# A change to a kernel

A Trainium2 kernel in raw Bass. Each change is traced through the code before it is run; then its result is given, and at the end why.

## The inputs

From the reference program:

~~~python
D_MODEL = 1024
BATCH = 1
SEQ = 512
DEPTH = 2
GRID_W = 64
CTX_LEN = 256
HEAD_DIM = 64
MIX_HALF = D_MODEL // 2
N_MOD = 9
D_FF = ((8 * D_MODEL // 3 + 127) // 128) * 128
EPS = 1e-6
ROPE_THETA = 10000.0
NEG = -1e30
N_EVEN = (DEPTH + 1) // 2
N_ODD = DEPTH // 2
A_HEADS = MIX_HALF // HEAD_DIM
A_KV_HEADS = A_HEADS // 4
WINDOW = 128
A_BLOCK = 128
A_W = A_HEADS * HEAD_DIM
A_KV = A_KV_HEADS * HEAD_DIM
B_GROUPS = MIX_HALF // HEAD_DIM
B_CHUNK = 128
B_W = B_GROUPS * HEAD_DIM
EVEN_SPLIT = [A_W, A_W + A_KV, A_W + 2 * A_KV, A_W + 2 * A_KV + B_W]
EVEN_IN = A_W + 2 * A_KV + 2 * B_W
EVEN_MIX = A_W + B_W
POOL_WINDOWS = (2, 4, 8, 16)
C_GROUPS = len(POOL_WINDOWS)
C_W = MIX_HALF
C_GROUP_W = C_W // C_GROUPS
D_HEADS = MIX_HALF // HEAD_DIM
D_W = D_HEADS * HEAD_DIM
NA_ROWS = 8
NA_COLS = 16
ODD_SPLIT = [C_W, C_W + D_W, C_W + 2 * D_W]
ODD_IN = C_W + 3 * D_W
ODD_MIX = C_W + D_W
DEPTH_2 = 1
HEAD_DIM_2 = 128
DN_HEADS = D_MODEL // 256
CONV_WIDTH = 4
CHUNK = 64
def setup_inputs(seed=0):
    out = dict(first_inputs(seed))
    for name, value in second_inputs(seed + 1).items():
        if name != "x":
            out[name + "_2"] = value
    return out
def setup_inputs(seed=0):
    import zlib
    import numpy as np
    out = dict(_drawn_inputs(seed))
    spreads = {}
    factors = {'ctx': 2.836,
     'a_q_gain': 8.0,
     'a_k_gain': 8.0,
     'a_sink': 8.0,
     'b_v_gain': 7.67,
     'b_bias': 3.44,
     'c_scale': 2.851,
     'd_q_gain': 8.0,
     'd_k_gain': 8.0,
     'd_rpb': 8.0,
     'norm_w_2': 5.685,
     'dn_dt_bias_2': 8.0,
     'dn_norm_w_2': 8.0,
     'q_norm_w_2': 8.0,
     'k_norm_w_2': 8.0}
    for name, (base, spread) in spreads.items():
        noise = np.random.default_rng([zlib.crc32(name.encode()), seed]).standard_normal(out[name].shape)
        drawn = base * np.exp(spread * noise) if base else spread * noise
        out[name] = jnp.asarray(drawn.astype(out[name].dtype))
    for name, factor in factors.items():
        out[name] = (out[name] * factor).astype(out[name].dtype)
    return out
~~~

## The kernel

This version passes the check below. Parts that the changes do not touch are left out, as marked.

~~~python
import concourse.bass as bass
from concourse import mybir
import math
import numpy as np
from contextlib import ExitStack
P = 128
D = 1024
KD = D // P
TX, TC = 512, 256
T = TX + TC
TZ = T + 2
ZROW = T + 64
# ... lines 13 to 115 left out
def build(nc, t):
# ... lines 117 to 123 left out
    with ctx:
# ... lines 125 to 155 left out
        ident = small("ident", [P])
# ... lines 157 to 172 left out
        rsum = small("rsum", [4])
        esink = small("esink", [4])
        rinv = small("rinv", [4])
# ... lines 176 to 178 left out
        psum = ctx.enter_context(nc.psum_tensor("psum", [P, 4096], f32))
# ... lines 180 to 483 left out
        def zcol(a):
            at = TC + a * P if a < TX // P else a * P - TX
            return slice(at, at + P)
# ... lines 487 to 539 left out
        def split_hi(act, n, i=0):
# ... lines 541 to 552 left out
            nc.scalar.activation(hi_of(n, i), x, ACT.Copy).then_inc(w_hi, 1)
# ... lines 554 to 615 left out
        def act_tiles(act, stage, use=None):
# ... lines 617 to 728 left out
        def shift_cols(k, c):
            layer, kind = NORM_SHIFT[k]
            return (slice(c, c + 4), mod[:, layer, kind, c:c + 4, :])
        def shifts_before(k, c):
            return 2 * NTH_OPERAND[k] + c // 4 + 1
        def operand_hi(act, k, c):
            if c % 4 == 0 and k in NORM_SHIFT:
                act.wait_ge(mod_done, MOD_OF_NORM[k] + (2 if k == 0 and c else 0))
                to, m = shift_cols(k, c)
                nc.scalar.activation(zh[:, to, SHIFT:TZ], m, ACT.Copy).then_inc(shift_hi, 1)
            for g, s, e, a in norm_parts(k):
                last = nc.scalar.activation(zh[:, c, a:a + e - s], h[:, c, s:e], ACT.Copy, scale=norm_scale(k)(c, g))
# ... lines 741 to 769 left out
        def z_forms(act, k, c):
# ... lines 771 to 773 left out
            nc.scalar.activation(raw_form[:, second, 0:HF], h[:, c, P:TX], ACT.Copy, scale=scale(c, 0))
            nc.scalar.activation(raw_form[:, first, TC:HF], h[:, c, 0:P], ACT.Copy, scale=scale(c, 0))
            nc.scalar.activation(raw_form[:, first, 0:TC], h[:, c, TX:T], ACT.Copy, scale=scale(c, 1)).then_inc(z_in, 1)
# ... lines 777 to 798 left out
        def z_hi(act, k, m):
            x, z = forms(m)
            act.wait_ge(z_made, 16 * FORM_NORMS[k] + made_at(k, m, 4))
            nc.scalar.activation(z[:, UNITS:2 * UNITS], x[:, 0:UNITS], ACT.Copy).then_inc(n_hi, 1)
# ... lines 803 to 807 left out
        def z_group_hi(act, k, g):
# ... lines 809 to 811 left out
            nc.scalar.activation(z[:, UNITS + a:UNITS + b], x[:, a:b], ACT.Copy).then_inc(n_hi, 1)
# ... lines 813 to 842 left out
        def norm_sums(pe, k):
            if k == 0:
                pe.wait_ge(x_sq, 6)
                for a in range(T // P):
                    to = NPS[k] + zcol(a).start
                    last = nc.tensor.matmul(psum[:, to:to + P], ssx[:, a:a + 1].to_broadcast([P, P]), ident[:],
# ... lines 849 to 885 left out
        def unnormed_hi(act, c):
            scale = norm_scale(5)(c, 0)
            if c == 0:
                act.wait_ge(mod_done, MOD_OF_NORM[5])
                layer, kind = NORM_SHIFT[5]
                nc.scalar.activation(zuh[:, :, TX:TX + 2], mod[:, layer, kind, :, 0:1].to_broadcast([P, KD, 2]), ACT.Copy).then_inc(shift_hi, 1)
            nc.scalar.activation(zuh[:, c, 0:TX], h[:, c, 0:TX], ACT.Copy, scale=scale).then_inc(n_hi, 1)
        def unnormed_lo(dve, c):
            scale = norm_scale(5)(c, 0)
            if c == 0:
                dve.wait_ge(shift_hi, shifts_before(5, 0))
                layer, kind = NORM_SHIFT[5]
                nc.vector.tensor_tensor(zul[:, :, TX:TX + 2], mod[:, layer, kind, :, 0:1].to_broadcast([P, KD, 2]), zuh[:, :, TX:TX + 2],
# ... lines 899 to 985 left out
        def formed_act(act, f, up, pairs):
            for k, n in enumerate(up.n):
# ... lines 988 to 995 left out
                def copy(to, step, read, read_first, at=0):
# ... lines 997 to 1001 left out
                    nc.scalar.activation(to[:], to_copy, ACT.Copy).then_inc(snapped, 1)
# ... lines 1003 to 1031 left out
                nc.scalar.activation(fhidh[:, k, HF:T], fup[:, 1, 0:HF], ACT.Copy).then_inc(f_silu, 1)
# ... lines 1033 to 1036 left out
                nc.scalar.activation(fhidh[:, k, 0:HF], fup[:, 0, 0:HF], ACT.Copy).then_inc(hid_hi, 1)
                if f == FORMED[0] and k == 1 and pairs == f * NJ:
                    c_rows_act(act, 1)
        def formed_dve(dve, f, up, pairs):
            late = []
            for k, n in enumerate(up.n):
# ... lines 1043 to 1059 left out
                def hidden_lo(k, jj, half):
                    at = slice(half * HF, half * HF + HF)
# ... lines 1062 to 1125 left out
                for part, col in ((slice(0, TC), HF + 1), (slice(TC, HF), HF)):
# ... lines 1127 to 1228 left out
        def ffn_dve(dve, f):
            k, layer, s = NORM_OF_FFN[f], f // 2, 2 * (f % 2)
            tok = ffn_parts(f)[0][0].tokens
            for up, down, pairs in ffn_parts(f):
                def hidden(n, j):
# ... lines 1234 to 1246 left out
                    elif f < 3:
# ... lines 1248 to 1257 left out
                        for g, _, _, a in up.parts:
                            part = slice(a, a + (TX, TC)[g])
# ... lines 1260 to 1285 left out
        def bc(ap, shape):
            return ap.unsqueeze(2).to_broadcast(shape)
        def mid(ap, n):
            return ap.unsqueeze(1).to_broadcast([P, n, ap.shape[-1]])
        chain = {}
        def link(eng, name, ins):
            chain[name] = chain.get(name, 0) + 1
            ins.then_inc(S(name + "_chain"), 1)
            eng.wait_ge(S(name + "_chain"), chain[name])
# ... lines 1295 to 1297 left out
        first_loads = [(csc, "csc"), (ident, "c_ident")]
# ... lines 1299 to 1317 left out
        def mod_rows(dve, j):
# ... lines 1319 to 1334 left out
            if i == 3:
                dve.wait_ge(mod_read, j + 1)
                m = mod[:, layer, kind, c:c + 4, 0:both]
                mod_finish(dve, layer, kind, slice(c, c + 4), both, nc.vector.tensor_tensor(
# ... lines 1339 to 1369 left out
        def ada_sums(act, b):
# ... lines 1371 to 1374 left out
            nc.scalar.activation(adarow[:, b % 2, :], psum[:, at:at + 512], ACT.Copy).then_inc(ada_row, 1)
        def ada_mod(dve, b):
            layer, col = ADA_ORDER[b]
            kind, c = col // 2, slice(4 * (col % 2), 4 * (col % 2) + 4)
# ... lines 1379 to 1393 left out
        def start_pe(pe):
            pe.wait_ge(first_in, 16 * len(first_loads))
            for a in range(6):
# ... lines 1397 to 1399 left out
                for c in range(KD):
                    last = nc.tensor.transpose(psum[:, a % 2 * 1024 + c * P:a % 2 * 1024 + (c + 1) * P],
                                               xin[:, a, c * P:(c + 1) * P], ident[:])
# ... lines 1403 to 1415 left out
        def start_act(act):
            act.wait_ge(first_in, 16 * len(first_loads))
            nc.scalar.activation(scc[:, :, 0:2], csc[:], ACT.Silu).then_inc(silu_c, 1)
            for a in (0, 2, 4):
# ... lines 1420 to 1424 left out
                nc.scalar.activation(*x_copy(a), ACT.Copy).then_inc(x_cp[0], 1)
# ... lines 1426 to 1465 left out
        def token_sums(c, squares, pick):
            for g in range(4):
                r = slice(32 * g, 32 * g + 32)
# ... lines 1469 to 1475 left out
        class Group:
# ... lines 1477 to 1485 left out
            def factors(self, it, a):
                return self.rr[:, 0, it.at + a:it.at + a + 1].to_broadcast([P, P])
# ... lines 1488 to 1503 left out
        def head_spread(pe, gr, i):
# ... lines 1505 to 1508 left out
            for a in range(it.tokens // P):
                last = nc.tensor.matmul(spread_at(gr, it)[:, a * P:(a + 1) * P], gr.factors(it, a), ident[:],
# ... lines 1511 to 1538 left out
        def head_reciprocals(dve, gr):
            dve.wait_ge(hn_sd, gr.number + 1)
            nc.vector.reciprocal(gr.rr[:, 0, 0:gr.total], gr.rr[:, 0, 0:gr.total]).then_inc(hn_r, 1)
# ... lines 1542 to 1560 left out
        at_qk, at_s, at_e, at_p, at_t, at_pc, at_pv, at_o = [S("att_" + x) for x in
            ("scores", "scores_read", "exp", "probs", "transposed", "probs_t", "pv", "out")]
        O0, PT0 = 3072, 2048
        class Unit:
# ... lines 1565 to 1568 left out
            def probs(self, c, w):
                return self.s[:, self.i % 2, c:c + w]
# ... lines 1571 to 1581 left out
        def att_pe(pe, name, fill):
            us = units[name]
            for i in range(len(us) + 2):
# ... lines 1585 to 1591 left out
                if 1 <= i < len(us) + 1:
                    u = us[i - 1]
                    pe.wait_ge(at_p, u.u + 1)
                    if u.i >= 1:
                        pe.wait_ge(at_pc, u.u)
                    for j in range(len(u.vals)):
                        last = nc.tensor.transpose(psum[:, PT0 + j * P:PT0 + (j + 1) * P],
                                                   u.probs(j * P, P), ident[:])
                    last.then_inc(at_t, 1)
                if i > 1:
                    u = us[i - 2]
                    pe.wait_ge(at_pc, u.u + 1)
                    if u.i >= 1:
                        pe.wait_ge(at_o, u.u)
# ... lines 1606 to 1610 left out
        def att_act(act, name, fill):
            us = units[name]
            for i in range(len(us) + 2):
                if 1 <= i < len(us) + 1:
                    u = us[i - 1]
                    act.wait_ge(at_t, u.u + 1)
                    if u.i >= 2:
                        act.wait_ge(at_pv, u.u - 1)
                    nc.scalar.activation(u.pt[:, u.u % 2, 0:len(u.vals) * P],
                                         psum[:, PT0:PT0 + len(u.vals) * P], ACT.Copy).then_inc(at_pc, 1)
                if i < len(us):
                    u = us[i]
                    w, k = len(u.vals) * P, u.u % 4
                    act.wait_ge(at_s, u.u + 1)
                    nc.scalar.activation(u.probs(0, w), u.probs(0, w), ACT.Exp, bias=nmx[:, k:k + 1],
                                         accum_out=rsum[:, k:k + 1]).then_inc(at_e, 1)
                fill(att_fills(name)[i])
        def att_dve(dve, name, fill, settle):
            us = units[name]
            def scale_scores(u):
                w, k = len(u.vals) * P, u.u % 4
                dve.wait_ge(at_qk, u.u + 1)
                if u.i > 1:
                    dve.wait_ge(at_t, u.u - 1)
                for c, cw, m, scale in u.segs:
                    ins = nc.vector.scalar_tensor_tensor(u.probs(c, cw), u.scores(c, cw), scale, m,
                                                         ALU.mult, ALU.add)
                link(dve, "dve", ins)
                link(dve, "dve", nc.vector.reduce_max(nmx[:, k:k + 1], u.probs(0, w), AX.X))
                nc.vector.tensor_scalar(nmx[:, k:k + 1], nmx[:, k:k + 1], -1.0, None, ALU.mult).then_inc(at_s, 1)
            def divide(u):
                w, k = len(u.vals) * P, u.u % 4
                dve.wait_ge(at_e, u.u + 1)
                link(dve, "dve", nc.vector.reciprocal(rinv[:, k:k + 1], rsum[:, k:k + 1]))
                nc.vector.tensor_scalar(u.probs(0, w), u.probs(0, w), rinv[:, k:k + 1], None,
                                        ALU.mult).then_inc(at_p, 1)
            for i in range(len(us) + 2):
                settle()
                if i < len(us):
                    scale_scores(us[i])
                fill(att_fills(name)[i])
                if i < len(us):
                    divide(us[i])
                if i > 1:
                    u = us[i - 2]
                    dve.wait_ge(at_pv, u.u + 1)
                    nc.vector.tensor_copy(u.out, u.output()).then_inc(at_o, 1)
        ev_loaded, ev_mask_in = consts, S("masks_loaded")
        EV_IN = 16 * len(const_loads) + 48
        EQ, EU, EO = ST["ev_qkv"], ST["ev_uv"], ST["ev_out"]
        e_sq, e_sum, e_root, e_r, e_spr, e_kn, e_rot, e_part, e_rope = [S("ev_" + x) for x in
            ("sq", "sum", "root", "r", "spread", "k_normed", "rotated", "rot_parts", "roped")]
        e_perm, v_tr, v_cp, v_sq, v_sum, v_gained = [S(x) for x in
# ... lines 1664 to 1674 stand in the diff
            def __init__(self, *stages):
                self.units = [(s, k, q) for s in stages for k in range(s.tiles) for q in range(s.chunks)]
                self.at, self.late = 0, []
            def take(self, count, within=False):
                part = self.units[self.at:self.at + count]
                if within:
                    part = [u for u in part if u[:2] == part[0][:2]]
                self.at += len(part)
                return part
            def left(self):
                return self.at < len(self.units)
            def finished(self):
                late, self.late = self.late, []
                return late
        def even_pool(pool):
            pool.wait_ge(tile_done, done(EQ.n[0] - 1))
            pool.dma_start(ropea[:], t["c_ropea"]).then_inc(ev_loaded, 16)
            pool.dma_start(wst[:], t["wst"]).then_inc(ev_loaded, 16)
            pool.dma_start(bbias[:], t["bbias"]).then_inc(ev_loaded, 16)
            pool.wait_ge(n_sum, 2)
            pool.dma_start(ev_mask[:], t["c_ev_mask"]).then_inc(ev_mask_in, 16)
            for i, u in enumerate(EUNITS):
                if i < 4:
                    pool.wait_ge(eq_hi, EQ_HI)
                else:
                    pool.wait_ge(at_pc, i - 3)
                nc.gpsimd.tensor_tensor(u.place[u.beside], u.query, u.place[u.r], ALU.subtract).then_inc(zq_lo, 1)
        class EvenUnit:
            def __init__(self, u, hd, n):
                self.u, self.hd, self.n = u, hd, n
                r = self.r = slice(hd % 2 * 64, hd % 2 * 64 + 64)
                self.beside = slice(64 - r.start, 128 - r.start)
                g, s = hd // 4, slice(n * P, (n + 1) * P)
                self.place = zq[:, hd % 2 * 2 + n % 2, :]
                lo, hi = (max(n - 1, 0), min(n + 1, 3)) if n < 4 else (0, -1)
                self.local = (hi - lo + 1) * P
                self.keys = [((kh[:, g, TX:T], kl[:, g, TX:T]), 256, 256)]
                if self.local:
                    near = slice(lo * P, (hi + 1) * P)
                    self.keys.append(((kh[:, g, near], kl[:, g, near]), 512, self.local))
                self.own_s = 1024 if u < SECOND_S or u % 2 else 0
                self.masks, self.mask_pe = None, []
                if u >= SECOND_S:
                    self.mask_pe = [(512, 0)] * (0 < n < 4) + [(512 + (n > 0) * P + P, P)] * (n < 3)
                elif n in (1, 2):
                    self.masks = (self.scores(512, 3 * P).rearrange("p (a k) -> p a k", a=3)[:, 0:3:2, :],
                                  ev_mask[:].rearrange("p (a k) -> p a k", a=2))
                elif n < 4:
                    self.masks = (self.scores(512 + (n == 0) * P, P), ev_mask[:, (n == 0) * P:(n == 0) * P + P])
                tiles = [4, 5] + list(range(lo, hi + 1))
                self.vals = [vdup[:, x, g, hd % 2, :] for x in tiles]
                self.c0, self.w, self.k = 256, len(tiles) * P, u % 4
                self.factor = 12 + 12 * (hd // 2) + 2 * n + hd % 2
                self.query, self.pair_out = ev[r, QROW + hd // 2, s], ev[:, QROW + hd // 2, s]
            def scores(self, c, w):
                return psum[:, self.own_s + c:self.own_s + c + w]
            def probs(self):
                return ev_s[:, self.u % 2, 0:self.w]
        SECOND_S = 32
        EUNITS = [EvenUnit(12 * m + 2 * n + j, 2 * m + j, n) for m in range(4) for n in range(6) for j in range(2)]
        NE = total["u"] = len(EUNITS)
# ... lines 1736 to 1748 left out
        def item_sums(pe, row, at, pick, sem, sq):
            for a in range(6):
                c = E_SUM + at + a * pick.shape[-1]
                last = token_sums(c, sq[:, a * P:(a + 1) * P], pick)
            last.then_inc(sem, 1)
        def qk_sums(pe, i):
            pe.wait_ge(e_sq, i + 1)
# ... lines 1756 to 1766 left out
        def qk_square(act, i):
# ... lines 1768 to 1771 left out
            nc.scalar.activation(esq[:, i % 2], ev[:, row, :], ACT.Square).then_inc(e_sq, 1)
        def qk_root(act, i):
            act.wait_ge(e_sum, i + 1)
            if i < 2:
                nc.scalar.activation(er[:, 6 * i:6 * i + 6], psum[:, E_SUM + 6 * i:E_SUM + 6 * i + 6], ACT.Sqrt,
                                     bias=eps_c[:, 0:1], scale=1.0 / 64).then_inc(e_root, 1)
            else:
                c = 12 * i - 12
                nc.scalar.activation(er[:, c:c + 12], psum[:, E_SUM + c:E_SUM + c + 12], ACT.Sqrt,
                                     bias=eps_c[:, 2:3], scale=1.0).then_inc(e_root, 1)
        def qk_factor(dve, i):
            dve.wait_ge(e_root, i + 1)
            if i < 2:
                nc.vector.reciprocal(er[:, 6 * i:6 * i + 6], er[:, 6 * i:6 * i + 6]).then_inc(e_r, 1)
            else:
                c = 12 * i - 12
                link(dve, "dve", nc.vector.reciprocal(er[:, c:c + 12], er[:, c:c + 12]))
                nc.vector.tensor_scalar(er[:, 48 + c:60 + c], er[:, c:c + 12], -1.0, None, ALU.mult).then_inc(e_r, 1)
        def k_spread(pe, i):
            pe.wait_ge(e_r, i + 1)
            if i:
                pe.wait_ge(e_kn, i)
            for a in range(6):
                last = nc.tensor.matmul(psum[:, E_SPR + a * P:E_SPR + (a + 1) * P],
                                        er[:, 6 * i + a:6 * i + a + 1].to_broadcast([P, P]), ident[:],
                                        start=True, stop=True)
            last.then_inc(e_spr, 1)
        def k_norm(dve, i):
            dve.wait_ge(e_spr, i + 1)
            nc.vector.scalar_tensor_tensor(ev[:, KROW + i, :], ev[:, KROW + i, :], cols[:, AK:AK + 1],
                                           psum[:, E_SPR:E_SPR + T], ALU.mult, ALU.mult).then_inc(e_kn, 1)
        ROTATIONS = [QROW, KROW, KROW + 1, QROW + 1, QROW + 2, QROW + 3]
        def rotate(pe, j):
            row = ROTATIONS[j]
            if row < 2:
                pe.wait_ge(e_kn, row + 1)
# ... lines 1808 to 1811 left out
            else:
                pe.wait_ge(e_perm, 1)
            nc.tensor.matmul(psum[:, E_ROT:E_ROT + TX], perm_a[:] if row < 2 else permqe[:], ev[:, row, 0:TX],
                             start=True, stop=True).then_inc(e_rot, 1)
        def rope(dve, j):
# ... lines 1817 to 1822 left out
            nc.vector.tensor_tensor(epart[:], psum[:, E_ROT:E_ROT + TX], sin, ALU.mult).then_inc(e_part, 1)
# ... lines 1824 to 1839 left out
        def beside_act(act, run, i, count):
# ... lines 1841 to 1862 left out
            if i in VV_GAIN:
                k = VV_GAIN[i]
                nc.scalar.activation(row(k), row(k), ACT.Copy, scale=cols[:, BV + k:BV + k + 1]).then_inc(v_gained, 1)
            if i == VV_ROOT:
                act.wait_ge(v_sum, 4)
                nc.scalar.activation(vr[:], psum[:, E_SUM + 64:E_SUM + 112], ACT.Sqrt,
                                     bias=eps_c[:, 0:1], scale=1.0 / 64).then_inc(e_root, 1)
        def beside_dve(dve, run, i, count):
# ... lines 1871 to 1886 left out
            if i == VV_ROOT + 1:
                dve.wait_ge(e_root, 7)
                link(dve, "dve", nc.vector.reciprocal(vr[:], vr[:]))
                nc.vector.tensor_scalar(vr[:], vr[:], 0.5, None, ALU.mult).then_inc(e_r, 1)
        def vv_rows_pe(pe, a):
# ... lines 1892 to 1895 left out
            for m in range(4):
                last = nc.tensor.transpose(psum[:, E_MIX + m * P:E_MIX + (m + 1) * P],
                                           ev[:, VVROW + m, a * P:(a + 1) * P], ident[:])
            last.then_inc(vv_tr, 1)
        def vv_rows_dve(dve, a):
# ... lines 1901 to 1904 left out
            nc.vector.tensor_tensor(by_head(vvt[:, a, :]), by_head(psum[:, E_MIX:E_MIX + 512]),
                                    r.unsqueeze(3).to_broadcast([P, 4, 2, 64]), ALU.mult).then_inc(vv_cp, 1)
        def mix_pe(pe, s):
# ... lines 1908 to 1912 left out
            for i in range(2):
                m = first + i
                for g in range(2):
                    r, c = slice(64 * g, 64 * g + 64), E_MIX + i * P
# ... lines 1917 to 1919 left out
        def mix_dve(dve, s):
            a, first = s % 6, s // 6 * 2
            mix = psum[:, E_MIX:E_MIX + 256].rearrange("p (m n) -> p m n", m=2)
# ... lines 1923 to 1927 left out
        def cat_hi(act, j):
# ... lines 1929 to 1931 left out
            else:
                act.wait_ge(at_o, 12 * (c - 4) + 12)
            for s, e, to in CAT_PARTS:
                last = nc.scalar.activation(zh[:, c, to:to + e - s], ev[:, row, s:e], ACT.Copy)
# ... lines 1936 to 1943 left out
        def even_pe(pe):
            def border(k):
                if k == 2:
                    qk_sums(pe, 0)
                if k == 3:
                    qk_sums(pe, 1)
                if k == 4:
                    k_spread(pe, 0)
                    rotate(pe, 0)
                if k == 5:
                    qk_sums(pe, 2)
            products(pe, EQ, zh, zl, **beside_first(pe, 1), then=border)
            run = Along(EU)
            for turn in range(EV_TURNS):
                if turn == 0:
                    k_spread(pe, 1)
                    rotate(pe, 1)
                    qk_sums(pe, 3)
                if turn == 1:
                    pe.wait_ge(e_kn, 2)
                    for a in range(6):
                        last = nc.tensor.transpose(psum[:, E_VT + a * P:E_VT + (a + 1) * P],
                                                   ev[:, VROW, a * P:(a + 1) * P], ident[:])
                    last.then_inc(v_tr, 1)
                    rotate(pe, 2)
                    qk_sums(pe, 4)
                if turn == 2:
                    rotate(pe, 3)
                    qk_sums(pe, 5)
                if turn == 3:
                    rotate(pe, 4)
                if turn == 4:
                    rotate(pe, 5)
                chunks_pe(pe, run, 3)
            pe.wait_ge(v_cp, 1)
            pe.wait_ge(ek_lo, EK_LO + 1)
            pe.wait_ge(drained, all_drained(EQ))
            pe.wait_ge(ev_mask_in, 16)
            def score(i):
                u = EUNITS[i]
                pe.wait_ge(zq_lo, i + 1)
                if u.hd == 4:
                    pe.wait_ge(ek_lo, EK_LO + 2)
                if i == SECOND_S:
                    pe.wait_ge(drained, all_drained(EU))
                elif i:
                    pe.wait_ge(at_e, i if i < SECOND_S else i - 1)
                for (k_hi, k_lo), c, w in u.keys:
                    masks = u.mask_pe if c == 512 else []
                    nc.tensor.matmul(u.scores(c, w), u.place, k_hi, start=True, stop=False)
                    last = nc.tensor.matmul(u.scores(c, w), u.place, k_lo, start=False, stop=not masks)
                    for at, m in masks:
                        last = nc.tensor.matmul(u.scores(at, P), ident[:], ev_mask[:, m:m + P], start=False,
                                                stop=(at, m) == masks[-1])
# ... lines 1998 to 2004 stand in the diff
                    last = nc.tensor.transpose(psum[:, E_PT + j * P:E_PT + (j + 1) * P],
                                               u.probs()[:, j * P:(j + 1) * P], ident[:])
                last.then_inc(at_t, 1)
            def values(i):
                pair = EUNITS[i:i + 2]
                pe.wait_ge(at_pc, i + 2)
                if i >= 2:
                    pe.wait_ge(at_o, i)
                tiles = len(pair[0].vals)
                for j in range(tiles):
                    for u in pair:
# ... lines 2016 to 2021 stand in the diff
                chunks_pe(pe, run, chunks_at(i))
                if i in VV_SUM:
                    vv_sums(pe, VV_SUM[i])
                if i >= 3 and i % 2:
                    values(i - 3)
                if i >= 1:
                    transposes(i - 1)
                if i in VV_STEPS:
                    vv_rows_pe(pe, VV_STEPS[i])
            score(SECOND_S + 1)
            for i in range(SECOND_S + 1, NE + 2):
                if i + 1 < NE:
                    score(i + 1)
                if i % 2:
                    values(i - 3)
                if i <= NE:
                    transposes(i - 1)
                if i in MIX_STEPS:
                    mix_pe(pe, MIX_STEPS[i])
            def chunk_there(q):
                pe.wait_ge(ev_cat_lo, CAT_CHUNKS.index(q) + 1)
            products(pe, EO, zh, zl, ready=chunk_there)
        def even_act(act):
            def along(n, k):
                if k == 0:
                    norm_logs(act, 1)
                    norm_roots(act, 1)
                if k in (3, 4, 6):
                    qk_root(act, {3: 0, 4: 1, 6: 2}[k])
                if k != 2:
                    qk_square(act, k if k < 2 else k - 1)
            act_tiles(act, EQ, along)
            run = Along(EU)
            def query_hi(i):
                u = EUNITS[i]
                return nc.scalar.activation(u.place[u.r], u.query, ACT.Copy)
            for turn in range(EV_TURNS):
                if turn < 3:
                    qk_root(act, turn + 3)
                beside_act(act, run, turn - EV_TURNS, 3)
                if turn in (2, 3):
                    act.wait_ge(e_rope, turn)
                    nc.scalar.activation(kh[:, turn - 2, :], ev[:, KROW + turn - 2, :], ACT.Copy).then_inc(ek_hi, 1)
                if turn == 3:
                    for i in range(4):
                        last = query_hi(i)
                    last.then_inc(eq_hi, 1)
            for i in range(NE + 2):
                if i < NE:
                    u = EUNITS[i]
                    act.wait_ge(at_s, i + 1)
                    nc.scalar.activation(u.probs(), u.scores(u.c0, u.w), ACT.Exp, bias=nmx[:, u.k:u.k + 1],
                                         scale=er[:, u.factor:u.factor + 1],
                                         accum_out=rsum[:, u.k:u.k + 1]).then_inc(at_e, 1)
                    nc.scalar.activation(esink[:, u.k:u.k + 1], cols[:, SINK + u.hd:SINK + u.hd + 1], ACT.Exp,
                                         bias=nmx[:, u.k:u.k + 1]).then_inc(at_sink, 1)
                if 1 <= i < NE - 3:
                    act.wait_ge(at_qk, i)
                    query_hi(i + 3)
                if 1 <= i <= NE:
                    u = EUNITS[i - 1]
                    act.wait_ge(at_t, i)
                    if i >= 3:
# ... lines 2085 to 2093 stand in the diff
            cat_hi(act, 7)
            form_act(act, 2, EO)
        def even_dve(dve):
            def along(n, k):
                if k == 2:
                    dve.wait_ge(n_r, 2)
                    nc.vector.tensor_scalar(permqe[:], perm_a[:], cols[:, AQ:AQ + 1], None, ALU.mult).then_inc(e_perm, 1)
                    link(dve, "dve", nc.vector.tensor_scalar(nsinks[:], cols[:, SINK:SINK + 8], -1.0, None, ALU.mult))
                if k in (3, 4):
                    qk_factor(dve, k - 3)
                if k == 5:
                    k_norm(dve, 0)
                    rope(dve, 0)
                if k == 6:
                    qk_factor(dve, 2)
            drain_to(dve, EQ, ev, norm=1, then=along)
            def maximum(i):
                u = EUNITS[i]
                m = nmx[:, u.k:u.k + 1]
                dve.wait_ge(at_qk, i + 1)
                if u.masks:
                    link(dve, "dve", nc.vector.tensor_tensor(u.masks[0], u.masks[0], u.masks[1], ALU.add))
                link(dve, "dve", nc.vector.reduce_max(m, u.scores(u.c0, u.w), AX.X))
                nc.vector.tensor_scalar(m, m, er[:, 48 + u.factor:49 + u.factor], nsinks[:, u.hd:u.hd + 1],
                                        ALU.mult, ALU.min).then_inc(at_s, 1)
            run = Along(EU)
            for turn in range(EV_TURNS):
                if turn == 0:
                    k_norm(dve, 1)
                rope(dve, turn + 1)
                if turn == 1:
                    dve.wait_ge(v_tr, 1)
                    for d in range(2):
                        last = nc.vector.tensor_copy(vdup[:, :, :, d, :], psum[:, E_VT:E_VT + T]
                                                     .rearrange("p (a g d) -> p a g d", a=6, g=2))
                    last.then_inc(v_cp, 1)
                if 1 <= turn <= 3:
                    qk_factor(dve, turn + 2)
                if turn == EV_TURNS - 1:
                    dve.wait_ge(e_r, 6)
                    dve.wait_ge(ev_mask_in, 16)
                    maximum(0)
                beside_dve(dve, run, turn - EV_TURNS, 3)
                if turn >= 3:
# ... lines 2138 to 2162 stand in the diff
            dve.wait_ge(mod_done, 12)
            form_dve(dve, 2, EO, lambda c, g: mod[:, 0, 5, c, g:g + 1])
        OX, OKV0, OKV, OO = ST["od_in_x"], ST["od_in_kv0"], ST["od_in_kv"], ST["od_out"]
        od_loaded, OD_IN = consts, EV_IN + 32
        nb_in = [S("nb_or_swa_loaded0"), S("nb_or_swa_loaded1")]
        q_padded = S("odd_query_padded")
        pool_in, pool_mm, pool_cp = S("pooled"), S("pool_sum"), S("pool_copied")
        o_sq, o_sum, o_factors, o_rep, o_spr, o_kn, o_vals, o_cat_hi, o_cat_lo = [S("odd_" + x) for x in
            ("sq", "sum", "factors", "repeated", "spread", "k_normed", "values_turned", "cat_hi", "cat_lo")]
        O_S, O_PT, O_AUX, O_OUT = (2048, 512), 2560, 3072, (3584, 1536)
        POOL_AT = (2048, 2560, 3584, 2048)
        GW, GH = 64, 8
        def rows_first(ap):
            return ap.rearrange("p (r c) -> p r c", c=GW)
        def columns_first(ap):
            return ap.rearrange("p (c r) -> p r c", r=GH)
        def query_tile(ap, n):
            return ap[:, n * P:(n + 1) * P]
        OD_BEFORE = (2, 1, 1, 1, 1)
        OD_CHUNKS = [2] * 18 + [1] * 6
        class OddUnit:
            def __init__(self, i):
                self.i, self.u, self.hd, self.n = i, total["u"] + i, i // 4, i % 4
                self.pair = i >= len(OD_CHUNKS) + 2
                self.second = i > len(OD_CHUNKS) + 2
                self.m, self.k = self.hd // 2, self.u % 4
                self.r = slice(self.hd % 2 * 64, self.hd % 2 * 64 + 64)
                k = okv[:, self.m, :]
                if self.n < 3:
                    at, self.bias = self.n * P, nbias[:, self.hd % 2, 0:512]
                    self.keys = [(k[:, at:at + 256], 0, 256), (k[:, TX:T], 256, 256)]
                    tiles = (self.n, self.n + 1, 4, 5)
                else:
                    self.bias = nbias[:, self.hd % 2, 256:768]
                    self.keys = [(k[:, TX:T], 0, 256), (k[:, 0:P], 256, P), (k[:, 3 * P:TX], 256 + P, P)]
                    tiles = (4, 5, 0, 3)
                v = self.m * P + self.r.start
                self.vals = [ovt[:, a, v:v + 64] for a in tiles]
                self.half = slice(64 * (i % 2), 64 * (i % 2) + 64)
                self.query = query_tile(ox[:, self.m if self.hd % 2 else 4 + self.m, :], self.n)
                if self.n < 3:
                    self.out = [(0, 64 + self.n * P, P)]
                else:
                    self.out = [(0, 448, 64), (64, 0, 64)]
                self.scale = orr[:, 8 * self.m + 2 * self.n + self.hd % 2:8 * self.m + 2 * self.n + self.hd % 2 + 1]
            def scores(self):
                at = O_S[self.pair and self.i % 2]
                return psum[:, at:at + 512]
            def probs(self):
                return od_s[:, self.i % 3, :]
            def sums(self):
                at = O_OUT[self.pair and self.i // 2 % 2]
# ... lines 2215 to 2266 left out
        def pool_copy(act, g):
            act.wait_ge(pool_mm, g + 1)
            nc.scalar.activation(h[:, 2 * g:2 * g + 2, TX:T], psum[:, POOL_AT[g]:POOL_AT[g] + TX]
                                 .rearrange("p (a n) -> p a n", a=2), ACT.Copy,
# ... lines 2271 to 2307 left out
        def od_reciprocal(dve, k):
            dve.wait_ge(o_factors, roots(k))
            nc.vector.reciprocal(od_factors(k), od_factors(k)).then_inc(o_factors, 1)
        def k_repeat(act, m):
            act.wait_ge(o_factors, factors(m + 1))
            nc.scalar.activation(osq[:, m % 2, :].rearrange("p (n d) -> p n d", n=12),
                                 od_factors(m + 1).unsqueeze(2).to_broadcast([P, 12, 64]),
                                 ACT.Copy).then_inc(o_rep, 1)
        SPANS = ((0, 4), (4, 6))
        def odd_spread(pe, m, part):
# ... lines 2318 to 2321 left out
            for a in range(first, end):
                c = O_AUX + (a - first) * P
                last = nc.tensor.matmul(psum[:, c:c + P], osq[:, m % 2, a * P:(a + 1) * P], ident[:],
# ... lines 2325 to 2332 left out
        def v_turn(pe, m, part):
# ... lines 2334 to 2339 left out
            for a in range(first, end):
                c = O_AUX + (a - first) * P
                last = nc.tensor.transpose(psum[:, c:c + P], okv[:, 4 + m, a * P:(a + 1) * P], ident[:])
            last.then_inc(o_vals, 1)
        def v_copy(act, m, part):
            act.wait_ge(o_vals, turned(m, part))
            first, end = SPANS[part]
            nc.scalar.activation(ovt[:, first:end, m * P:(m + 1) * P], psum[:, O_AUX:O_AUX + (end - first) * P]
                                 .rearrange("p (a n) -> p a n", n=P), ACT.Copy).then_inc(o_vals, 1)
# ... lines 2349 to 2360 left out
        def odd_cat_hi(act, c):
# ... lines 2362 to 2365 left out
            else:
                act.wait_ge(at_o, OU0 + 8 * (c - 4) + 8)
            x, like = cat_source(c)
            nc.scalar.activation(like(zh[:, c, TC:T]), x, ACT.Copy).then_inc(o_cat_hi, 1)
# ... lines 2370 to 2373 left out
        def odd_pe(pe):
# ... lines 2375 to 2417 left out
            def transposes(i):
                u = OUNITS[i]
                pe.wait_ge(at_p, u.u + 1)
                if i:
                    pe.wait_ge(at_pc, u.u)
                for j in range(4):
                    last = nc.tensor.transpose(psum[:, O_PT + j * P:O_PT + (j + 1) * P],
                                               u.probs()[:, j * P:(j + 1) * P], ident[:])
                last.then_inc(at_t, 1)
            def values(i):
# ... lines 2428 to 2431 left out
                if i:
                    pe.wait_ge(at_o, pair[0].u - 2 * pair[0].second)
# ... lines 2434 to 2472 left out
        def odd_act(act):
# ... lines 2474 to 2497 left out
            for i in range(NO + 3):
                if i < NO:
                    u = OUNITS[i]
                    act.wait_ge(at_s, u.u + 1)
                    nc.scalar.activation(u.probs(), u.probs(), ACT.Exp, bias=nmx[:, u.k:u.k + 1],
                                         accum_out=rsum[:, u.k:u.k + 1]).then_inc(at_e, 1)
                beside_splits(act, run, od_chunks(i), hi_beside)
                if 2 <= i < NO + 2:
# ... lines 2506 to 2509 left out
                    nc.scalar.activation(od_pt[:, i % 2, :], psum[:, O_PT:O_PT + 512], ACT.Copy).then_inc(at_pc, 1)
                if i >= 4 and i % 2 == 0:
                    act.wait_ge(at_pv, OU0 + i - 2)
                    for u in OUNITS[i - 4:i - 2]:
                        for c, to, w in u.out:
                            ins = nc.scalar.activation(ox[u.r, 4 + u.m, to:to + w], u.sums()[:, c:c + w], ACT.Copy)
                    ins.then_inc(at_o, 2)
# ... lines 2517 to 2545 left out
        def odd_dve(dve):
# ... lines 2547 to 2603 left out
            def scale_scores(u):
# ... lines 2605 to 2610 left out
                link(dve, "dve", nc.vector.scalar_tensor_tensor(u.probs(), u.scores(), u.scale, u.bias,
                                                                ALU.mult, ALU.add))
                link(dve, "dve", nc.vector.reduce_max(m, u.probs(), AX.X))
                nc.vector.tensor_scalar(m, m, -1.0, None, ALU.mult).then_inc(at_s, 1)
            def divide(u):
                r = slice(u.k, u.k + 1)
                dve.wait_ge(at_e, u.u + 1)
                link(dve, "dve", nc.vector.reciprocal(rinv[:, r], rsum[:, r]))
                nc.vector.tensor_scalar(u.probs(), u.probs(), rinv[:, r], None, ALU.mult).then_inc(at_p, 1)
            for i in range(NO + 3):
                if i < NO:
                    scale_scores(OUNITS[i])
                if 1 <= i <= NO:
                    divide(OUNITS[i - 1])
# ... lines 2625 to 2721 left out
        def bank(b, n=512):
# ... lines 2723 to 2734 left out
        C = slice(0, 64)
        CHUNKS = (slice(0, 64), slice(64, 128))
# ... lines 2737 to 2754 left out
        def dn_head_pe(pe, a):
            w, buf = waiter(pe), dnbs[a % 2]
            tok = slice(4 + a * P, 4 + (a + 1) * P)
# ... lines 2758 to 2762 left out
            for hd in range(4):
                for r in CHUNKS:
                    nc.tensor.matmul(bank4(BET)[r, hd, 64:128], buf["xx"][:, hd, C], CUM[:, r], start=True, stop=True)
                for r in CHUNKS:
                    last = nc.tensor.matmul(bank4(BET)[r, hd, C], buf["uc"][:, hd, C], ident[:, r],
# ... lines 2768 to 2780 left out
            for hd in range(4):
                nc.tensor.transpose(bank4(KT)[:, hd], dn[:, 4 + hd, tok], ident[:])
                last = nc.tensor.transpose(bank4(VT)[:, hd], dn[:, 8 + hd, tok], ident[:])
            last.then_inc(dp.sem, 1)
        def dn_invert_pe(pe, pair):
            w = waiter(pe)
            for a in pair:
# ... lines 2788 to 2790 left out
                for hd in range(4):
                    for r in CHUNKS:
                        last = nc.tensor.matmul(bank4(ROW + a % 2)[r, hd, C], dnbs[a % 2]["uu"][r, hd, C], ident[r, r],
# ... lines 2794 to 2836 left out
        def dn_state_pe(pe, pair, fill):
# ... lines 2838 to 2854 left out
            def update(a, half):
                w(dd, f"v{half}", a)
                r = slice(64 * half, 64 * half + 64)
# ... lines 2858 to 2861 left out
            def output(a):
                buf = dnbs[a % 2]
                for hd in range(4):
                    o = bank4(TB[a % 2])[:, hd]
                    nc.tensor.matmul(o, buf["vn"][:, hd], buf["at_"][:, hd], start=True, stop=False)
                    for half in range(2):
                        c = slice(64 * half, 64 * half + 64)
# ... lines 2869 to 2890 left out
        def dn_pair_act(act, pair, fill):
            w = waiter(act)
            def run(out, in_, f=ACT.Copy, **kw):
# ... lines 2894 to 2917 left out
            for a in pair:
                w(dp, "uw", a)
                nc.scalar.activation(dnbs[a % 2]["xx"][:], bank4(TB[a % 2]), ACT.Copy)
# ... lines 2921 to 2927 left out
        def dn_pair_dve(dve, pair, fill):
# ... lines 2929 to 2939 left out
            for a in pair:
                buf, sm = dnbs[a % 2], SM + 3 * (a % 2)
                b4 = dncol[:, BETA, a * 4:a * 4 + 4]
                tok = slice(4 + a * P, 4 + (a + 1) * P)
# ... lines 2944 to 2990 left out
            for a in pair:
                buf, sm = dnbs[a % 2], SM + 3 * (a % 2)
                for half in range(2):
                    r = slice(64 * half, 64 * half + 64)
# ... lines 2995 to 3004 left out
        def dn_pe(pe):
# ... lines 3006 to 3024 left out
            for a in range(4):
                last = nc.tensor.transpose(psum[:, BA0 + a * NBA:BA0 + (a + 1) * NBA],
                                           drr[0:NBA, 1, a * P:(a + 1) * P], ident[0:NBA, 0:NBA])
# ... lines 3028 to 3045 left out
        def dn_act(act):
# ... lines 3047 to 3061 left out
            nc.scalar.activation(wbah[:], wba[:], ACT.Copy).then_inc(ba_w, 1)
# ... lines 3063 to 3091 left out
            nc.scalar.activation(odnh[:], dz[:], ACT.Copy).then_inc(dn_hi, 1)
# ... lines 3093 to 3188 left out
        def sw_units(hd):
            us = []
            x = sx[hd % 2]
            for b in range(4):
                s = slice(b * P, (b + 1) * P)
# ... lines 3194 to 3206 left out
        def swa_pool(pool):
# ... lines 3208 to 3223 left out
            pool.wait_ge(at_o, NU_ODD + 16)
# ... lines 3225 to 3241 left out
        def sw_k_squares(act, hd):
            act.wait_ge(at_o, NU_ODD + 4 * hd)
# ... lines 3244 to 3285 left out
        def swa_pe(pe):
# ... lines 3287 to 3290 left out
            for hd in range(4):
# ... lines 3292 to 3295 left out
                pe.wait_ge(at_o, NU_ODD + 4 * hd)
                for g in range(3):
# ... lines 3298 to 3300 left out
                    for a in range(4):
                        last = nc.tensor.transpose(psum[:, SW_VT + a * P:SW_VT + (a + 1) * P],
                                                   x[:, 6 + g, a * P:(a + 1) * P], ident[:])
# ... lines 3304 to 3312 left out
        def swa_act(act):
# ... lines 3314 to 3323 left out
            for hd in range(4):
# ... lines 3325 to 3329 left out
                for g in range(3):
                    act.wait_ge(svt_tr, 3 * hd + g + 1)
                    nc.scalar.activation(svt[:, g], psum[:, SW_VT:SW_VT + TX].rearrange("p (a n) -> p a n", a=4),
                                         ACT.Copy).then_inc(svt_cp, 1)
# ... lines 3334 to 3387 left out
        def tail_pe(pe):
# ... lines 3389 to 3391 left out
            def transpose_chunk(c):
# ... lines 3393 to 3395 left out
                for a in range(4):
                    to = row_bank(c // 4, a) + c % 4 * P
                    last = nc.tensor.transpose(psum[:, to:to + P], h[:, c, a * P:(a + 1) * P], ident[:])
# ... lines 3399 to 3406 left out
        def tail_act(act):
            act.wait_ge(drained, all_drained(SZ))
            nc.scalar.activation(szt[:], szt[:], ACT.Silu).then_inc(sz_silu, 1)
            def sigmoid_of(n, k):
                if k == 1:
                    act.wait_ge(sz_m, 1)
                    nc.scalar.activation(osh[:], oswa[:], ACT.Copy).then_inc(os_hi, 1)
# ... lines 3414 to 3416 left out
            def upper(c):
                act.wait_ge(mg_d, c + 1)
                nc.scalar.activation(zh[:, c, TC:T], gs[:, c, :], ACT.Copy).then_inc(mg_hi, 1)
            act_tiles(act, BS, lambda n, k: upper(k - 1) if k else None)
            upper(KD - 1)
            def copy_rows(half):
                for a in range(4):
                    act.wait_ge(o_tr, 4 * half + a + 1)
                    nc.scalar.activation(outb[:, a, half * 512:half * 512 + 512],
                                         psum[:, row_bank(half, a):row_bank(half, a) + 512], ACT.Copy).then_inc(o_cp, 1)
# ... lines 3427 to 3429 left out
        def tail_dve(dve):
            def gates(n, k):
                if k == 0:
                    dve.wait_ge(sz_silu, 1)
                    dve.wait_ge(at_o, NU_ODD + 16)
# ... lines 3435 to 3672 left out
~~~

## The check

Each version is built for the chip and then run in the instruction-level simulator with its race detector on. The run must end, and the outputs must be finite and agree with the reference within bounds. A version can fail by a data race, a semaphore race, a deadlock, NaN or inf, wrong values, a read of memory that it has not written, or a refusal by the build. The simulator fills memory that was never written with NaN and refuses most reads of bytes that still belong to an earlier tile. The race detector takes semaphore waits and drains, with what follows from them, as order. Queue order serves between TensorE's matmuls and transposes, except in the row-tile case below; on another engine it does not order a compute instruction's write after an earlier compute instruction's read, whatever the distance. It also counts as data races, when nothing orders them, two engines on one PSUM bank and 32-partition quadrant, reads included; two matmuls from different row tiles of one tiling mode into one bank and quadrant; and two Pool instructions in which different Q7 cores both read or both write the same 16 partitions, the cores being counted from each operand's start partition. A wait on an engine's compute instruction covers its earlier compute instructions. Most reads of SBUF or PSUM bytes last written under another tensor's name are refused, padding included.

## Change 1, to the kernel above

~~~diff
--- before.py
+++ after.py
@@ -1664,11 +1664,12 @@
             ("ev_perm", "v_transposed", "v_copied", "vv_sq", "vv_sum", "vv_gained")]
         g_sq, g_cube, g_tanh, g_done = [S(x) for x in ("gelu_sq", "gelu_cube", "gelu_tanh", "gelu_done")]
         at_sink, zq_lo = S("att_sink"), S("ev_query_lo")
-        ek_hi, eq_hi, ek_lo = e_sq, e_sq, e_kn
+        ek_hi, eq_hi, ek_lo, ev_summed = e_sq, e_sq, e_kn, e_perm
         EK_HI, EQ_HI, EK_LO = 6, 9, 2
         vv_tr, vv_cp, mx_mm, mx_d, ev_cat_hi, ev_cat_lo = [S(x) for x in
             ("vv_transposed", "vv_copied", "mix_sum", "mix_done", "ev_cat_hi", "ev_cat_lo")]
-        E_SUM, E_SPR, E_ROT, E_VT, E_S, E_PT, E_OUT, E_MIX = 3584, 2048, 3072, 2048, 1024, 2048, 3072, 3584
+        E_SUM, E_SPR, E_ROT, E_VT, E_S, E_PT, E_OUT, E_INV, E_MIX = 3584, 2048, 3072, 2048, 1024, 2048, 3072, 3328, 3584
+        SUMMED = 1
         KROW, VROW, QROW, VVROW, UROW = 0, 2, 3, 7, 11
         GELU_CUBE, GELU_IN = 0.044715, math.sqrt(2 / math.pi)
         class Along:
@@ -1998,7 +1999,7 @@
                 last.then_inc(at_qk, 1)
             def transposes(i):
                 u = EUNITS[i]
-                pe.wait_ge(at_p, i + 1)
+                pe.wait_ge(at_e, i + 1)
                 if i >= 1:
                     pe.wait_ge(at_pc, i)
                 for j in range(len(u.vals)):
@@ -2016,6 +2017,10 @@
                         last = nc.tensor.matmul(psum[u.r, E_OUT:E_OUT + P], u.vals[j],
                                                 ev_pt[:, u.u % 2, j * P:(j + 1) * P],
                                                 start=j == 0, stop=j == tiles - 1)
+                pe.wait_ge(at_p, i + 2)
+                for u in pair:
+                    last = nc.tensor.matmul(psum[u.r, E_INV:E_INV + P], rinv[:, u.k:u.k + 1].to_broadcast([P, 64]),
+                                            ident[:], start=True, stop=True)
                 last.then_inc(at_pv, 2)
             for i in range(SECOND_S + 1):
                 score(i)
@@ -2085,9 +2090,9 @@
                         act.wait_ge(at_pv, (i - 1) // 2 * 2)
                     nc.scalar.activation(ev_pt[:, u.u % 2, 0:u.w], psum[:, E_PT:E_PT + u.w], ACT.Copy).then_inc(at_pc, 1)
                 if i >= 3 and i % 2:
-                    u = EUNITS[i - 3]
                     act.wait_ge(at_pv, i - 1)
-                    nc.scalar.activation(u.pair_out, psum[:, E_OUT:E_OUT + P], ACT.Copy).then_inc(at_o, 2)
+                    nc.scalar.activation(EUNITS[i - 3].pair_out, psum[:, E_OUT:E_OUT + P],
+                                         ACT.Copy).then_inc(ev_summed, 2)
                 beside_act(act, run, i, chunks_at(i))
                 if i in CAT_STEPS:
                     cat_hi(act, CAT_STEPS[i])
@@ -2138,25 +2143,27 @@
                     g = turn - 3
                     dve.wait_ge(ek_hi, EK_HI + g + 1)
                     nc.vector.tensor_tensor(kl[:, g, :], ev[:, KROW + g, :], kh[:, g, :], ALU.subtract).then_inc(ek_lo, 1)
-            def divide(i):
-                u = EUNITS[i]
-                r = slice(u.k, u.k + 1)
-                dve.wait_ge(at_sink, i + 1)
+            def inverse(i):
+                r = slice(EUNITS[i].k, EUNITS[i].k + 2)
+                dve.wait_ge(at_sink, i + 2)
                 link(dve, "dve", nc.vector.tensor_tensor(rsum[:, r], rsum[:, r], esink[:, r], ALU.add))
-                link(dve, "dve", nc.vector.reciprocal(rinv[:, r], rsum[:, r]))
-                nc.vector.tensor_scalar(u.probs(), u.probs(), rinv[:, r], None, ALU.mult).then_inc(at_p, 1)
+                nc.vector.reciprocal(rinv[:, r], rsum[:, r]).then_inc(at_p, 2)
+            def divided(i):
+                out = EUNITS[i].pair_out
+                dve.wait_ge(ev_summed, SUMMED + i + 2)
+                nc.vector.tensor_tensor(out, out, psum[:, E_INV:E_INV + P], ALU.mult).then_inc(at_o, 2)
             for i in range(NE + 2):
-                if SECOND_S <= i < NE:
+                if 1 <= i < NE:
                     maximum(i)
-                if 1 <= i <= NE:
-                    divide(i - 1)
-                if 1 <= i < SECOND_S:
-                    maximum(i)
+                if i >= 2 and i % 2 == 0 and i <= NE:
+                    inverse(i - 2)
                 if i - 1 in VV_STEPS:
                     vv_rows_dve(dve, VV_STEPS[i - 1])
                 if i - 1 in MIX_STEPS:
                     mix_dve(dve, MIX_STEPS[i - 1])
                 beside_dve(dve, run, i, chunks_at(i - 1) if i else 0)
+                if i >= 3 and i % 2:
+                    divided(i - 3)
                 if i - 1 in CAT_STEPS:
                     cat_lo(dve, CAT_STEPS[i - 1])
             cat_lo(dve, 7)
~~~

### Trace

1. Hunks in order.
   - Names: `ev_summed` aliases `e_perm`. `E_INV`=3328 is new, in bank 6 (3072–3583) beside `E_OUT`=3072. `SUMMED`=1.
   - PE `transposes`: the wait changes from `at_p` to `at_e`.
   - PE `values`: a wait on `at_p` i+2, then two matmuls of broadcast `rinv` against `ident` into `E_INV`; `at_pv` moves to the last of them.
   - ACT: the copy to `pair_out` now increments `ev_summed` by 2 instead of `at_o`.
   - DVE: `divide` becomes `inverse` (a pair of columns, `at_p` += 2) and `divided` (in-place multiply, `at_o` += 2). `maximum` always comes first in a trip.

2. Algebra. The old code scaled exp by 1/(sum + sink) per query row before the transpose. Now `ev_pt` holds raw exp, transposed. `E_OUT` has the head dimension on partitions `u.r` and queries on columns, so the factor must vary by column. The new matmul gives out[m,n] = sum over p of rinv[p]·ident[p,n] = rinv[n], for 64 rows m. That is the right factor, and each unit writes its own `u.r` half. `maximum` takes the min with `nsinks`, so exponents stay at most 0 and sum plus sink is about 1 or more. There is no overflow, and the late scaling is the same in relative terms.

3. Operand rules. `rinv[:, u.k:u.k + 1].to_broadcast([P, 64])` with `ident` has the shape family of `k_spread`: K=128, N=128, one bank. `divided` takes one SBUF input and one PSUM input on VectorE and writes SBUF. The Trainium skill's PSUM page allows at most one PSUM tensor input, which holds here.

4. Does `start=True` on `E_INV` harm `E_OUT`, in the same bank and quadrants? The skill's PSUM page says first_mm clears bits over the bank and quadrants written, not data. Both `E_OUT` groups have issued their stop matmul at j=tiles-1 before the `E_INV` matmuls, and the next pair's groups begin with start. The cleared bits are never used. All these matmuls contract over 128 partitions, so there are no different row tiles.

5. Bank 6 between engines. For pair 0, PE writes both regions and then `at_pv` reaches 2. ACT at i=3 waits `at_pv` 2, reads `E_OUT`, and sets `ev_summed` to 3. DVE `divided(0)` waits `SUMMED + i + 2` = 3, then reads `E_INV`. So ACT and DVE reads of the bank do not overlap. PE `values(2)` waits `at_o` 2, which only `divided(0)` supplies, and that follows both reads. The earlier tenant is `E_ROT`, read by `rope`; `at_p` 2 comes from DVE after all ropes, before the `E_INV` write. The first `E_OUT` write comes before that wait, but `maximum(0)` also follows the ropes in the last turn through `at_s`, `at_e` and `at_pc` 2, so it is covered.

6. Semaphore counts.
   - `e_perm`: one increment in `along`, then 24 increments of 2 from ACT. PE's `e_perm` 1 waits lie in `rotate`, before any `values`. For pair 46, `divided` waits 49 = 1+48.
   - `at_p`: 24×2 = 48, the old total, so `u.u + 1` in the odd layer keeps its base.
   - `at_o`: 48 again, now all from DVE; `cat_hi(act, 7)` waits 12·3+12 = 48.
   - Can odd ACT increments of `at_o` mix in? ACT itself waits for 48 first.

7. Trips by hand for deadlock.
   - DVE i=2: `maximum(2)` needs `score(2)` (`at_e` 2, from ACT trip 1); `inverse(0)` needs `at_sink` 2 (ACT trip 1).
   - PE i=3: `score(3)`, then `values(0)` needs `at_pc` 2 (ACT trip 2) and `at_p` 2 (DVE trip 2); then `transposes(2)` needs `at_e` 3 and `at_pc` 2. ACT trip 3 needs `at_t` 3 and `at_pv` 2. DVE trip 3 runs `maximum(3)`, then `divided(0)`.
   - Middle, PE i=33: `score(34)` waits `at_e` 33 (ACT trip 32, from `maximum(32)`); `values(30)` waits `at_p` 32 (`inverse(30)`, DVE trip 32) and `at_o` 30 (`divided(28)`, DVE trip 31). Every supplier is earlier.
   - Last: `inverse(46)` at i=48 is within `i <= NE`; PE i=49 runs `values(46)`; ACT i=49 copies; DVE i=49 runs `divided(46)`. The range 50 includes 49.

8. Does `cat_hi` in ACT's trip now block DVE? Where it waits `at_o`, `divided` supplies it in a DVE trip numbered no later. ACT increments `ev_summed` and runs `beside_act` before `cat_hi`, and `beside_dve` of trip i can need at most that. The insides of `beside_*` and `CAT_STEPS` are partly left out; nothing printed forms a cycle.

9. Slots of four. `EUNITS[i].k` is 0 or 2 for even i, so `k:k+2` stays in range and covers both units.
   - `rsum`/`esink`: `exp(i+4)` waits `at_s` i+5 from `maximum(i+4)`, queued on DVE after `inverse(i)` in trip i+2. A wait on that instruction covers the earlier ones. `at_sink` i+2 follows both exps and both sink values, so nothing unwritten is read.
   - Is the in-place add visible to `reciprocal`? `link` waits between them.
   - `rinv`: `inverse(i+4)` runs in trip i+6; `divided(i)` in trip i+3 already waited for ACT after `at_pv`, hence after PE's read.

10. `ev_s`, two slots. With the DVE pass gone, ACT writes and PE reads. `transposes(i)` waits `at_e` i+1, the exp's own increment. Reuse: `exp(i)` follows ACT's trip i-1 wait on `at_t` i-1, so unit i-2 has been transposed. `ev_pt` keeps its `at_pv` guard: at ACT i=3, unit 2 waits for pair 0.

11. `pair_out`. ACT writes, and DVE rewrites after `ev_summed`. `cat_hi` waits `at_o`, now DVE's completion. The later columns' `u.query` reads touch other slices `s`. For `cat_lo`, lines are left out, but it needs the `zh` part that ACT makes after that `at_o` wait.

12. Waits lost with `at_p` in `transposes`. PE now learns of DVE progress through `at_e` (which follows `at_s`) and, each pair, through `at_p`. `E_PT` in banks 4–5 had DVE readers `k_norm` and the `vdup` copy, closed by `pe.wait_ge(v_cp, 1)` and `e_kn`. Bank 7 steps (`vv_rows_pe`, `mix_pe`) carry waits in lines left out; whether any leaned on the stronger `at_p` order cannot be seen there.

13. Weighing. No printed line gives a fault. The riskiest new access is DVE's read of `E_INV` in the bank ACT reads and PE rewrites; `dve.wait_ge(ev_summed, SUMMED + i + 2)` and PE's `pe.wait_ge(at_o, i)` close it. The residue is the unseen bank 7 waits. The forecast is that the version will pass.

Verdict before the run: it passes the check (chance of passing: 86 in 100).

### Result

The version passed the check. It also gave the right result on a Trainium2 chip.

## Why change 1 passed

A near version failed with a data race:

~~~text
PsumBankConflict: PSUM bank conflict (core 0): PE WRITE(psum) and the earlier DVE READ(psum) both use PSUM bank 6, partitions 0-31, and nothing orders them: the earlier instruction is DVE instruction #931 and engine PE is only synchronized with DVE instructions through #930.
Prior Instruction I-8248 : DVE TensorTensor out=[dt.float32@ev_103_set+5120:[[11520, 128], [1, 128]]] in=[dt.float32@ev_103_set+5120:[[11520, 128], [1, 128]], dt.float32@psum_set+3328:[[4096, 128], [1, 128]]] op=AluOpType.mult  update:S[att_out]+=2
[cut]
~~~

From that version to this one:

~~~diff
--- before.py
+++ after.py
@@ -2011,5 +2011,5 @@
                 pe.wait_ge(at_pc, i + 2)
                 if i >= 2:
-                    pe.wait_ge(ev_summed, SUMMED + i)
+                    pe.wait_ge(at_o, i)
                 tiles = len(pair[0].vals)
                 for j in range(tiles):
@@ -2019,6 +2019,4 @@
                                                 start=j == 0, stop=j == tiles - 1)
                 pe.wait_ge(at_p, i + 2)
-                if i >= 2:
-                    pe.wait_ge(at_o, i)
                 for u in pair:
                     last = nc.tensor.matmul(psum[u.r, E_INV:E_INV + P], rinv[:, u.k:u.k + 1].to_broadcast([P, 64]),
~~~

The place most likely to break is PSUM bank 6. `E_OUT` = 3072 and `E_INV` = 3328 both lie in 3072–3583, and each pair uses the bank for PE's writes, ACT's copy of `E_OUT` and DVE's multiply by `E_INV`.

In this version `values(i)`, for `i >= 2`, has `pe.wait_ge(at_o, i)` before the first `E_OUT` matmul. In this loop only `divided` now raises `at_o`. It first waits `ev_summed`, which ACT raises after reading `E_OUT`, so that one wait covers both readers.

The near version waited `ev_summed` at that point and `at_o` only before the `E_INV` matmuls. `ev_summed` proves ACT's copy, not DVE's multiply, so where no other wait covers that multiply, the next pair's `E_OUT` matmuls could write columns 3072 to 3199 while DVE read 3328 onward. The message names that read (`psum_set+3328`, `S[att_out]+=2`). Its output, `ev_103_set+5120`, is row 6, column 512, which is pair 44. The PE instruction is not named, but the `E_INV` matmuls wait `at_o` in both versions, so the edit gives new order only to the `E_OUT` matmuls, here those of `values(46)`. For earlier pairs PE also gets the order through `at_s` of a later `maximum` and ACT.

The deciding rule, from the message and the Trainium skill's PSUM page, is that two engines conflict by bank and 32-partition quadrant, even at disjoint columns. In the kernel before the change ACT was the bank's only reader in this loop, and its copy raised `at_o`.

The trace in hindsight. The forecast was right. Step 5 decided it: it put `E_OUT` and `E_INV` in one bank and closed PE's rewrite with `at_o` 2, "which only `divided(0)` supplies, and that follows both reads". The near version's message confirms that this wait carries the order for the last pair, `values(46)` after `divided(44)`.

Recounted: 24 pairs give `at_p` and `at_o` 48; `divided(46)` waits 49; `E_INV` is in bank 6.

Steps 8, 11 and 12 leaned on left-out lines (`beside_*`, `cat_lo`, the bank 7 steps). The pass settles those doubts for the simulator; the chip run shows only a right result.

To carry over. When a change adds a second region, read by another engine, to a PSUM bank and 32-partition quadrant already in use, check that the next write anywhere in that bank and quadrant waits for the last reader of either region, not just for the reader of the columns being overwritten.
